# Start-up loads of the first projection step split into halves and spread over the SP and ACT queues, with the bias-line transfers moved later in the block-load loop

A Trainium2 kernel in raw Bass, reviewed for correctness before it was run.

## The reference

~~~python
import math
import jax, jax.numpy as jnp
from jax import lax
import numpy as np
D_MODEL = 1024
BATCH = 1
SEQ = 512
DEPTH = 1
ATTN_HEADS = 8
ATTN_KV_HEADS = 2
HEAD_DIM = 64
ATTN_WIDTH = ATTN_HEADS * HEAD_DIM
WINDOW = 128
ATTN_BLOCK = 128
N_BUCKETS = 32
MAX_DISTANCE = 128
SSD_HEADS = 8
SSD_HEAD_DIM = 64
SSD_INNER = SSD_HEADS * SSD_HEAD_DIM
SSD_STATE = 128
SSD_GROUPS = 2
SSD_CONV = 4
SSD_CHUNK = 128
MIX_WIDTH = ATTN_WIDTH + SSD_INNER
PEER_HEADS = 8
N_KEYS = 128
N_EXPERTS = N_KEYS * N_KEYS
PEER_KEY_DIM = 256
PEER_HALF = PEER_KEY_DIM // 2
PEER_TOPK = 16
PEER_BLOCK = 128
EPS = 1e-6
KV_COLS = ATTN_KV_HEADS * HEAD_DIM
XBC_COLS = SSD_INNER + 2 * SSD_GROUPS * SSD_STATE
OFF_K = ATTN_WIDTH
OFF_V = OFF_K + KV_COLS
OFF_Z = OFF_V + KV_COLS
OFF_XBC = OFF_Z + SSD_INNER
OFF_DT = OFF_XBC + XBC_COLS
IN_COLS = OFF_DT + SSD_HEADS
kernel_name = 'hymba_swa_ssd_peer_block'
def rms_norm(x, w):
    xf = x.astype(jnp.float32)
    y = xf * lax.rsqrt(jnp.mean(xf * xf, axis=-1, keepdims=True) + EPS)
    return (y * w.astype(jnp.float32)).astype(x.dtype)
def t5_bucket(dist):
    n = jnp.maximum(dist, 0)
    max_exact = N_BUCKETS // 2
    nf = jnp.maximum(n, 1).astype(jnp.float32)
    large = max_exact + (jnp.log(nf / max_exact) / math.log(MAX_DISTANCE / max_exact)
                         * (N_BUCKETS - max_exact)).astype(jnp.int32)
    large = jnp.minimum(large, N_BUCKETS - 1)
    return jnp.where(n < max_exact, n, large)
def sliding_window_attention(q, k, v, sinks, rel_bias):
    b, s = q.shape[0], q.shape[1]
    nb = s // ATTN_BLOCK
    grp = ATTN_HEADS // ATTN_KV_HEADS
    qb = q.reshape(b, nb, ATTN_BLOCK, ATTN_KV_HEADS, grp, HEAD_DIM)
    def band(t):
        tp = jnp.pad(t, ((0, 0), (ATTN_BLOCK, 0), (0, 0), (0, 0)))
        tp = tp.reshape(b, nb + 1, ATTN_BLOCK, ATTN_KV_HEADS, HEAD_DIM)
        return jnp.concatenate([tp[:, :-1], tp[:, 1:]], axis=2)
    kb, vb = band(k), band(v)
    scores = jnp.einsum('bnqhgd,bnkhd->bnhgqk', qb, kb).astype(jnp.float32) * (HEAD_DIM ** -0.5)
    qi = jnp.arange(ATTN_BLOCK)[:, None]
    kj = jnp.arange(2 * ATTN_BLOCK)[None, :]
    dist = qi + ATTN_BLOCK - kj
    in_window = (dist >= 0) & (dist < WINDOW)
    key_pos = jnp.arange(nb)[:, None, None] * ATTN_BLOCK - ATTN_BLOCK + kj[None]
    valid = in_window[None] & (key_pos >= 0)
    bias = rel_bias[t5_bucket(dist)].astype(jnp.float32)
    bias = bias.transpose(2, 0, 1).reshape(ATTN_KV_HEADS, grp, ATTN_BLOCK, 2 * ATTN_BLOCK)
    scores = jnp.where(valid[None, :, None, None], scores + bias, -jnp.inf)
    sink = sinks.astype(jnp.float32).reshape(ATTN_KV_HEADS, grp)[:, :, None, None]
    m = jnp.maximum(jnp.max(scores, axis=-1, keepdims=True), sink)
    p = jnp.exp(scores - m)
    denom = jnp.sum(p, axis=-1, keepdims=True) + jnp.exp(sink - m)
    probs = (p / denom).astype(v.dtype)
    out = jnp.einsum('bnhgqk,bnkhd->bnqhgd', probs, vb)
    return out.reshape(b, s, ATTN_WIDTH)
def causal_depthwise_conv(x, w, bias):
    kw = w.shape[0]
    y = lax.conv_general_dilated(x, w[:, None, :], window_strides=(1,), padding=[(kw - 1, 0)],
                                 dimension_numbers=('NWC', 'WIO', 'NWC'),
                                 feature_group_count=x.shape[-1])
    return y + bias
def ssd_scan(x, dt, A, Bm, Cm):
    f32 = jnp.float32
    b, s, h, p = x.shape
    c = s // SSD_CHUNK
    L = SSD_CHUNK
    g = SSD_GROUPS
    r = h // g
    X = (x.astype(f32) * dt[..., None]).reshape(b, c, L, g, r, p)
    a = (dt * A).reshape(b, c, L, g, r).transpose(0, 3, 4, 1, 2)
    a_cum = jnp.cumsum(a, axis=-1)
    Bg = Bm.astype(f32).reshape(b, c, L, g, -1)
    Cg = Cm.astype(f32).reshape(b, c, L, g, -1)
    seg = a_cum[..., :, None] - a_cum[..., None, :]
    causal = jnp.tril(jnp.ones((L, L), dtype=bool))
    Lmat = jnp.where(causal, jnp.exp(jnp.where(causal, seg, 0.0)), 0.0)
    CB = jnp.einsum('bclgn,bcsgn->bgcls', Cg, Bg)
    y_diag = jnp.einsum('bgrcls,bcsgrp->bclgrp', CB[:, :, None] * Lmat, X)
    decay_to_end = jnp.exp(a_cum[..., -1:] - a_cum).transpose(0, 3, 4, 1, 2)
    states = jnp.einsum('bclgn,bclgrp->bcgrpn', Bg, X * decay_to_end[..., None])
    chunk_decay = jnp.exp(a_cum[..., -1]).transpose(3, 0, 1, 2)
    def step(h_prev, inp):
        st, dec = inp
        return h_prev * dec[..., None, None] + st, h_prev
    h0 = jnp.zeros((b, g, r, p, Bg.shape[-1]), f32)
    _, prev_states = lax.scan(step, h0, (states.transpose(1, 0, 2, 3, 4, 5), chunk_decay))
    decay_from_start = jnp.exp(a_cum).transpose(0, 3, 4, 1, 2)
    y_off = jnp.einsum('bclgn,cbgrpn->bclgrp', Cg, prev_states) * decay_from_start[..., None]
    return (y_diag + y_off).reshape(b, s, h, p)
def hybrid_mixer(xn, w_in, conv_w, conv_b, dt_bias, a_log, d_skip, ssd_norm_w, sinks, w_out, rel_bias):
    b, s, _ = xn.shape
    proj = xn @ w_in
    q = proj[..., :OFF_K].reshape(b, s, ATTN_HEADS, HEAD_DIM)
    k = proj[..., OFF_K:OFF_V].reshape(b, s, ATTN_KV_HEADS, HEAD_DIM)
    v = proj[..., OFF_V:OFF_Z].reshape(b, s, ATTN_KV_HEADS, HEAD_DIM)
    z = proj[..., OFF_Z:OFF_XBC]
    xbc = proj[..., OFF_XBC:OFF_DT]
    dt_raw = proj[..., OFF_DT:]
    attn_out = sliding_window_attention(q, k, v, sinks, rel_bias)
    xbc = jax.nn.silu(causal_depthwise_conv(xbc, conv_w, conv_b))
    xs = xbc[..., :SSD_INNER].reshape(b, s, SSD_HEADS, SSD_HEAD_DIM)
    Bm = xbc[..., SSD_INNER:SSD_INNER + SSD_GROUPS * SSD_STATE].reshape(b, s, SSD_GROUPS, SSD_STATE)
    Cm = xbc[..., SSD_INNER + SSD_GROUPS * SSD_STATE:].reshape(b, s, SSD_GROUPS, SSD_STATE)
    dt = jax.nn.softplus(dt_raw.astype(jnp.float32) + dt_bias.astype(jnp.float32))
    A = -jnp.exp(a_log.astype(jnp.float32))
    y = ssd_scan(xs, dt, A, Bm, Cm) + d_skip.astype(jnp.float32)[:, None] * xs.astype(jnp.float32)
    y = y.reshape(b, s, SSD_INNER) * jax.nn.silu(z.astype(jnp.float32))
    ssd_out = rms_norm(y, ssd_norm_w).astype(xn.dtype)
    return jnp.concatenate([attn_out, ssd_out], axis=-1) @ w_out
def peer(xn, w_query, sub_keys1, sub_keys2, expert_down, expert_up):
    f32 = jnp.float32
    b, s, d = xn.shape
    q = (xn @ w_query).reshape(b, s, PEER_HEADS, 2, PEER_HALF).astype(f32)
    s1 = jnp.einsum('bshk,nk->bshn', q[..., 0, :], sub_keys1.astype(f32))
    s2 = jnp.einsum('bshk,nk->bshn', q[..., 1, :], sub_keys2.astype(f32))
    v1, i1 = lax.top_k(s1, PEER_TOPK)
    v2, i2 = lax.top_k(s2, PEER_TOPK)
    cand = (v1[..., :, None] + v2[..., None, :]).reshape(b, s, PEER_HEADS, PEER_TOPK * PEER_TOPK)
    cand_idx = (i1[..., :, None] * N_KEYS + i2[..., None, :]).reshape(b, s, PEER_HEADS, PEER_TOPK * PEER_TOPK)
    top_s, pos = lax.top_k(cand, PEER_TOPK)
    idx = jnp.take_along_axis(cand_idx, pos, axis=-1)
    gates = jax.nn.softmax(top_s, axis=-1)
    nblk = s // PEER_BLOCK
    def to_blocks(t):
        return t.reshape((b, nblk, PEER_BLOCK) + t.shape[2:]).swapaxes(0, 1)
    def eval_block(args):
        xb, ib, gb = args
        u = expert_down[ib]
        pre = jnp.einsum('bthkd,btd->bthk', u, xb).astype(f32)
        act = (jax.nn.gelu(pre, approximate=False) * gb).astype(xb.dtype)
        return jnp.einsum('bthk,bthkd->btd', act, expert_up[ib])
    out = lax.map(eval_block, (to_blocks(xn), to_blocks(idx), to_blocks(gates)))
    return out.swapaxes(0, 1).reshape(b, s, d)
def setup_inputs(seed: int = 0) -> dict:
    key = jax.random.key(seed)
    ks = jax.random.split(key, 20)
    f32 = jnp.float32
    nrm = lambda k, shape, scale: (jax.random.normal(k, shape, f32) * scale)
    dt0 = jnp.exp(jax.random.uniform(ks[5], (DEPTH, SSD_HEADS), f32)
                  * (math.log(0.1) - math.log(0.001)) + math.log(0.001))
    return {
        'x': nrm(ks[0], (BATCH, SEQ, D_MODEL), 1.0),
        'norm_mix': 1.0 + nrm(ks[1], (DEPTH, D_MODEL), 0.05),
        'w_in': nrm(ks[2], (DEPTH, D_MODEL, IN_COLS), D_MODEL ** -0.5),
        'conv_w': nrm(ks[3], (DEPTH, SSD_CONV, XBC_COLS), SSD_CONV ** -0.5),
        'conv_b': nrm(ks[4], (DEPTH, XBC_COLS), 0.02),
        'dt_bias': dt0 + jnp.log(-jnp.expm1(-dt0)),
        'a_log': jnp.log(jax.random.uniform(ks[6], (DEPTH, SSD_HEADS), f32, 1.0, 16.0)),
        'd_skip': 1.0 + nrm(ks[7], (DEPTH, SSD_HEADS), 0.1),
        'ssd_norm_w': 1.0 + nrm(ks[8], (DEPTH, SSD_INNER), 0.05),
        'attn_sinks': nrm(ks[9], (DEPTH, ATTN_HEADS), 1.0),
        'w_out': nrm(ks[10], (DEPTH, MIX_WIDTH, D_MODEL), MIX_WIDTH ** -0.5),
        'rel_bias': nrm(ks[11], (N_BUCKETS, ATTN_HEADS), 0.5),
        'norm_ffn': 1.0 + nrm(ks[12], (DEPTH, D_MODEL), 0.05),
        'w_query': nrm(ks[13], (DEPTH, D_MODEL, PEER_HEADS * PEER_KEY_DIM), D_MODEL ** -0.5),
        'sub_keys1': nrm(ks[14], (DEPTH, N_KEYS, PEER_HALF), PEER_HALF ** -0.5),
        'sub_keys2': nrm(ks[15], (DEPTH, N_KEYS, PEER_HALF), PEER_HALF ** -0.5),
        'expert_down': nrm(ks[16], (DEPTH, N_EXPERTS, D_MODEL), D_MODEL ** -0.5),
        'expert_up': nrm(ks[17], (DEPTH, N_EXPERTS, D_MODEL), PEER_HEADS ** -0.5),
        'norm_final': 1.0 + nrm(ks[18], (D_MODEL,), 0.05),
    }
def reference(x, norm_mix, w_in, conv_w, conv_b, dt_bias, a_log, d_skip, ssd_norm_w, attn_sinks,
              w_out, rel_bias, norm_ffn, w_query, sub_keys1, sub_keys2, expert_down, expert_up,
              norm_final):
    h = x
    for l in range(DEPTH):
        h = h + hybrid_mixer(rms_norm(h, norm_mix[l]), w_in[l], conv_w[l], conv_b[l], dt_bias[l],
                             a_log[l], d_skip[l], ssd_norm_w[l], attn_sinks[l], w_out[l], rel_bias)
        h = h + peer(rms_norm(h, norm_ffn[l]), w_query[l], sub_keys1[l], sub_keys2[l],
                     expert_down[l], expert_up[l])
    return rms_norm(h, norm_final)
_drawn_inputs = setup_inputs
def setup_inputs(seed=0):
    import zlib
    import numpy as np
    out = dict(_drawn_inputs(seed))
    spreads = {}
    factors = {'attn_sinks': 3.907}
    for name, (base, spread) in spreads.items():
        noise = np.random.default_rng([zlib.crc32(name.encode()), seed]).standard_normal(out[name].shape)
        drawn = base * np.exp(spread * noise) if base else spread * noise
        out[name] = __import__('jax').numpy.asarray(drawn.astype(out[name].dtype))
    for name, factor in factors.items():
        out[name] = (out[name] * factor).astype(out[name].dtype)
    return out
~~~

## The kernel before

This version passed the check below.

Parts that the change does not touch are left out, as marked.

~~~python
import itertools
import math
from contextlib import ExitStack
import numpy as np
import concourse.bass as bass
from concourse import mybir
ALU = mybir.AluOpType
ACT = mybir.ActivationFunctionType
AX = mybir.AxisListType
F32 = mybir.dt.float32
I32 = mybir.dt.int32
U32 = mybir.dt.uint32
P = 128
D = 1024
KT = D // P
SEQ = 512
NT = SEQ // P
HEADS, KV_HEADS, HD = 8, 2, 64
WINDOW = 128
N_BUCKETS, MAX_DISTANCE = 32, 128
SH, SP, SN, SG = 8, 64, 128, 2
SR = SH // SG
CONV = 4
XBC = SH * SP + 2 * SG * SN
NXB = XBC // P
PH, NK, TOPK = 8, 128, 16
SLOTS = PH * TOPK
NS = 4 * SLOTS
NQ = 4 * PH
EPS = 1e-6
NEG = -1e30
LOWEST = -3.0e38
LW = 3 * P
RING = 5
VW = P + SH
S_VD = NXB
S_K = NXB + 1
S_Q = NXB + 2
STEPS = NXB + 6
NBLK = NXB + 9
HEAD_ORDER = (0, 1, 4, 5, 2, 3, 6, 7)
RING_E = 10
OUT_HEADS = 3
SHARE = 4
# ... lines 45 to 48 left out
LAST_IN_RING = [max((i for i in range(n) if ring_slot(i) == ring_slot(n)), default=None) for n in range(NBLK)]
LOADS_IN_RING = [1 + sum(ring_slot(i) == ring_slot(n) for i in range(n)) for n in range(NBLK)]
def by_dve(s):
    return s < OUT_HEADS * TOPK and s % SHARE == SHARE - 1
DVE_DONE = list(itertools.accumulate(int(by_dve(s)) for s in range(NS)))
PE_DONE = [s + 1 - DVE_DONE[s] for s in range(NS)]
GROUPS = []
# ... lines 56 to 58 left out
N_BEFORE = {s0: i for i, (s0, _) in enumerate(itertools.chain(*GROUPS))}
GROUP_OF = [i for i, (_, _n) in enumerate(itertools.chain(*GROUPS)) for _ in range(_n)]
def layer(nc, x, x_t, w_in_blocks, w_vd, norm_mix, conv_w, conv_b, dt_bias, a_log, d_skip, ssd_norm_w, sinks, w_out,
          rel_bias, bucket_line, norm_ffn, w_query, keys1_t, keys2_t, experts_du, norm_final, out):
    line_dram = nc.dram_tensor("line_scratch", (P, HEADS * LW), F32, kind="Internal").ap()
    with ExitStack() as ctx:
        def sb(name, shape, dt=F32):
            return ctx.enter_context(nc.sbuf_tensor(name, shape, dt))
        SEMS = {}
        def sem(name):
            if name not in SEMS:
                SEMS[name] = ctx.enter_context(nc.semaphore(name))
# ... lines 71 to 75 left out
        def slot(i, n=1, of=arena):
            return of[:, i * D:(i + n) * D]
        xnT = slot(0, 4).rearrange("p (t k c) -> p t k c", t=NT, k=KT)
        ring = slot(4, RING).rearrange("p (s k c) -> p s k c", s=RING, k=KT)
        PAD = CONV - 1
        xraw = arena[:, 9 * D:9 * D + NXB * (SEQ + PAD)].rearrange("p (j t) -> p j t", j=NXB)
# ... lines 82 to 142 left out
        keysT = found[:, 1792:2048].rearrange("p (s n) -> p s n", s=2)
        ident = sb("ident", [P, P])
        tri = sb("tri", [P, P])
        ones = sb("ones", [P, P])
        state = sb("state", [P, 512])
        wn = sb("wn", [P, 512])
        wmix = sb("wmix", [P, KT])
        rb = sb("rb", [N_BUCKETS + 1, HEADS])
        hrow = sb("hrow", [P, 4, SH])
        ss = sb("ss", [P, 16])
        dtv = sb("dtv", [P, 8, NT * SH])
        sm = sb("sm", [P, 12, SH])
        iota16i = sb("iota16i", [P, TOPK], I32)
        sq = sb("sq", [P, 8])
        rz = sb("rz", [P, 2, NT])
        ps = [ctx.enter_context(nc.psum_tensor(f"ps{i}", [P, 512], F32)) for i in range(8)]
        B_XS, B_BC, B_SEG, B_OFF, B_ACUM, B_ATT, B_SUM = 2, 3, (4, 5), 4, 5, (6, 7), 6
        MIX_BANKS = [(0, 1), (3, 3), (3, 3), (3, 3)]
        XT_BANKS = [(1, 1), (0, 2), (0, 2), (0, 2)]
        def step_bank(n):
            return n % 4 if n < NXB else (n - S_K) % 2
        def z_bank(t):
            return 0 if t else 1
        def out_bank(c, b):
            return b if c == 0 else 2 * b
        def query_bank(q):
            return 1 if q < 2 or q % 2 == 0 else 3
        def acc(t, b):
            return ps[4 + 2 * (t % 2) + b]
        def heads(z):
            return z.rearrange("p (h c) -> p h c", h=SH)
        def per_head(z):
            return z.unsqueeze(2).to_broadcast([P, SH, SP])
        block = ctx.enter_context(nc.Block())
        def link(eng, ins, name, count):
            count[name] = count.get(name, 0) + 1
            ins.then_inc(sem(name), 1)
            eng.wait_ge(sem(name), count[name])
        LOADS = {}
        @block.sync
        def _(sp):
            def block_in(n):
                sp.dma_start(ring[:, ring_slot(n)], w_in_blocks[n].rearrange("p (k c) -> p k c", k=KT)
                             ).then_inc(sem(f"ring{ring_slot(n)}"), 16)
            for t in range(NT):
                sp.dma_start(xnT[:, t], x_t[t].rearrange("p (k c) -> p k c", k=KT)).then_inc(sem(f"xt_in{t}"), 16)
                if t == 0:
                    sp.dma_start(wmix[:], norm_mix).then_inc(sem("wmix_in"), 16)
                    block_in(0)
            block_in(1)
            for t in range(NT):
                sp.dma_start(h[:, t, :], x[0, t * P:(t + 1) * P, :]).then_inc(sem(f"x_in{t}"), 16)
            sp.dma_start(buckets, bucket_line).then_inc(sem("line_in"), 16)
            sp.dma_start(rb[0:N_BUCKETS, :], rel_bias).then_inc(sem("line_in"), 16)
            for n in range(2, NBLK):
                if n >= RING:
                    sp.wait_ge(sem("step_ps"), steps_through(LAST_IN_RING[n]))
                block_in(n)
                if n == 2:
                    sp.dma_start(cw, conv_w).then_inc(sem("conv_in"), 16)
                    sp.dma_start(cb, conv_b).then_inc(sem("conv_in"), 16)
                if n == 4:
                    sp.dma_start(w_vd_sb, w_vd.rearrange("p (k c) -> p k c", k=KT)).then_inc(sem("wvd_in"), 16)
                    for i, row in enumerate((dt_bias, a_log, d_skip, sinks)):
                        sp.dma_start(hrow[:, i, :], row.to_broadcast([P, SH])).then_inc(sem("rows_in"), 16)
                    sp.dma_start(wn[:], ssd_norm_w.to_broadcast([P, 512])).then_inc(sem("rows_in"), 16)
                    sp.dma_start(keysT[:, 0, :], keys1_t).then_inc(sem("keys_in"), 16)
                    sp.dma_start(keysT[:, 1, :], keys2_t).then_inc(sem("keys_in"), 16)
                if n == 6:
                    sp.wait_ge(sem("line_done"), 1)
                    spread = bass.AP(line_dram.tensor, 0, [[LW, HEADS], [HEADS * LW, P], [1, LW]])
                    sp.dma_start(spread, line.unsqueeze(1).to_broadcast([HEADS, P, LW])).then_inc(sem("line_out"), 16)
                if n == 9:
                    sp.wait_ge(sem("line_out"), 16)
                    skew = bass.AP(line_dram.tensor, P - 1, [[HEADS * LW - 1, P], [LW, HEADS], [1, 2 * P]])
                    sp.dma_start(bias, skew).then_inc(sem("bias_in"), 16)
                if n == 11:
                    sp.dma_start(wo, w_out.rearrange("(k p) c -> p k c", p=P)).then_inc(sem("wo_in"), 16)
                if n == 12:
                    sp.dma_start(early_w, norm_ffn.to_broadcast([P, D])).then_inc(sem("early_w_in"), 16)
                if n == 14:
                    for q in range(2):
                        sp.dma_start(w_head[q], w_query[q].rearrange("p (k j c) -> p k j c", k=KT, j=2)
                                     ).then_inc(sem(f"wq_in{q}"), 16)
            sp.wait_ge(sem("z_ps"), NT)
            for q in (2, 3):
                sp.dma_start(w_head[q], w_query[q].rearrange("p (k j c) -> p k j c", k=KT, j=2)).then_inc(sem(f"wq_in{q}"), 16)
            sp.wait_ge(sem("wo_half"), 4)
            sp.wait_ge(sem("row_free"), PE_DONE[TOPK - 1])
            for j in range(2):
                sp.dma_start(w_head[4][:, :, j, :], w_query[4].rearrange("p (k j c) -> p k j c", k=KT, j=2)[:, :, j, :]
                             ).then_inc(sem("wq_in4"), 16)
            sp.wait_ge(sem("wo_half"), 2 * NT)
            for q in range(5, PH):
                sp.dma_start(w_head[q], w_query[q].rearrange("p (k j c) -> p k j c", k=KT, j=2)
                             ).then_inc(sem(f"wq_in{q}"), 16)
            sp.dma_start(w_ffn, norm_ffn.to_broadcast([P, D])).then_inc(sem("wffn_in"), 16)
            sp.dma_start(w_fin, norm_final.rearrange("o (k c) -> o k c", k=KT).to_broadcast([P, KT, P])
                         ).then_inc(sem("wffn_in"), 16)
            for t in range(NT):
                for b in range(2):
                    sp.wait_ge(sem("final_ready"), 2 * t + b + 1)
                    half = slice(512 * b, 512 * b + 512)
                    sp.dma_start(out[0, t * P:(t + 1) * P, half], xn2[t % 2][:, half]).then_inc(sem(f"stored{t}"), 16)
            for t in range(NT):
                sp.wait_ge(sem(f"stored{t}"), 32)
        @block.gpsimd
        def _(gp):
            n = {}
            g = nc.gpsimd
            link(gp, gp.memset(ones[:], 1.0), "const", n)
            link(gp, gp.affine_select(out=ident[:], in_=ones[:], compare_op=ALU.is_equal, fill=0.0, base=0,
                                      pattern=[[-1, P]], channel_multiplier=1), "const", n)
            link(gp, gp.affine_select(out=tri[:], in_=ones[:], compare_op=ALU.is_ge, fill=0.0, base=0,
                                      pattern=[[1, P]], channel_multiplier=-1), "const", n)
            link(gp, gp.iota(iota16i[:], pattern=[[1, TOPK]], base=0, channel_multiplier=0), "const", n)
            for j in range(NXB):
                link(gp, gp.memset(xraw[:, j, 0:PAD], 0.0), "const", n)
            LOADS["const"] = n["const"]
            def skip(c):
                gp.wait_ge(sem("nat_sb"), 2 * c + 1)
# ... lines 264 to 303 left out
                        gp.wait_ge(sem("row_free"), PE_DONE[user])
                gp.indirect_dma_start(rows[b], None, experts_du, bass.IndirectOffsetOnAxis(
                    ap=idx[:, (q // PH) % 2, q % PH * TOPK + i:q % PH * TOPK + i + 1], axis=0)
                    ).then_inc(sem(f"row{b}"), 16)
            skip(0)
            gate(0)
            state_decay(1)
            skip(1)
            add_off(1)
            skip(2)
            gate(1)
            state_decay(2)
            add_off(2)
            gather(0)
            gate(2)
            gather(1)
            skip(3)
            gather(2)
            gather(5)
            add_off(3)
            gather(3)
            gather(7)
            gate(3)
            gather(10)
            gather(4)
            gather(6)
            gather(8)
            gather(9)
            gather(11)
            gather(12)
            gather(13)
            gather(14)
            gather(15)
            gather(16)
            gather(17)
            gather(18)
            gather(19)
            for s in range(20, NS):
                gather(s)
        @block.scalar
        def _(act):
            n = {}
            def copy(o, i, name, func=ACT.Copy, **kw):
                link(act, nc.scalar.activation(o, i, func, **kw), name, n)
            for t in range(NT):
                act.wait_ge(sem(f"x_in{t}"), 16)
                copy(slot(19), h[:, t, :], "sq_x", ACT.Square, accum_out=ss[:, t:t + 1])
            act.wait_ge(sem("x_rms"), 1)
            act.wait_ge(sem("const"), LOADS["const"])
            for t in range(NT):
                copy(r_diag[:, t, :], ident[:], "r_diag", scale=ss[:, 8 + t:9 + t])
            act.wait_ge(sem("r_ps"), 1)
            copy(r_all, ps[5][:], "r_all")
            act.wait_ge(sem("line_ps"), 1)
            copy(line, ps[4][0:HEADS, 0:LW], "line_done")
            act.wait_ge(sem("conv_in"), 32)
            for j in range(NXB):
                act.wait_ge(sem("conv_done"), j + 1)
                copy(xconv[:, j, :], xconv[:, j, :], "conv_act", ACT.Silu, bias=cb[:, j:j + 1])
            def values():
                act.wait_ge(sem("dt_taken"), 2)
                for t in range(NT):
                    copy(v_sb[:, t, :], ps[6 + t // 2][:, t % 2 * VW:t % 2 * VW + P], "v_out", scale=ss[:, 8 + t:9 + t])
            def dt_exps():
                act.wait_ge(sem("dt_abs"), 1)
                copy(dtv[:, 2, :], dtv[:, 1, :], "dt_exp", ACT.Exp, scale=-1.0)
                copy(hrow[:, 1, :], hrow[:, 1, :], "dt_exp", ACT.Exp)
            def gates_z(t):
                act.wait_ge(sem("z_ps"), t + 1)
                act.wait_ge(sem("rz_ready"), 1)
                copy(zs[t], ps[z_bank(t)][:], "z_tanh", ACT.Tanh, scale=rz[:, 0, t:t + 1])
            def ssd_start(c):
                act.wait_ge(sem("acum_ps"), c + 1)
                if c:
                    act.wait_ge(sem("seg_sb"), SH * c)
                if c > 1:
                    act.wait_ge(sem("off_read"), c - 1)
                    act.wait_ge(sem("state_dec"), c - 1)
                copy(sm[:, 0, :], ps[B_ACUM][:, 0:8], "acum_sb")
                copy(sm[:, 1, :], ps[B_ACUM][:, 0:8], "decays", ACT.Exp)
                copy(sm[:, 2, :], ps[B_ACUM][:, 8:16], "decays", ACT.Exp)
                act.wait_ge(sem("nat_ps"), c + 1)
                if c:
                    act.wait_ge(sem("xdt"), c)
                    act.wait_ge(sem("y_skip"), c)
                    act.wait_ge(sem("state_ps"), c)
                    if c > 1:
                        act.wait_ge(sem("y_off"), c - 1)
                copy(xs, ps[B_XS][:], "nat_sb")
# ... lines 393 to 448 left out
            def group(s0, n_slots):
                part = slice(s0 % 16, s0 % 16 + n_slots)
                act.wait_ge(sem("dots"), s0 + n_slots)
                nc.scalar.activation(gel[:, part], pre[:, part], ACT.Gelu).then_inc(sem("gelu"), 1)
# ... lines 453 to 547 left out
            for q in range(OUT_HEADS, NQ):
                t, r = divmod(q, PH)
                for s0, n_slots in GROUPS[q]:
                    group(s0, n_slots)
                    done = s0 + n_slots - q * TOPK
                    if done == 8 and t and r == 0:
                        final_squares(t - 1)
                    if done == 8 and t + 1 < NT and r == 4:
                        squared(t + 1)
                    if done == 12:
                        if q + 2 < NQ:
                            query(q + 2)
                        if q + 1 < NQ:
                            exp_gates(q + 1)
                    if done == 16:
                        if q + 2 < NQ:
                            keyed(q + 2)
                        if t + 1 < NT and r == 5:
                            transposed(t + 1, 0)
                            transposed(t + 1, 1)
            final_squares(NT - 1)
        @block.vector
        def _(dve):
            n = {}
            v = nc.vector
            def go(ins, name="dve_step"):
                link(dve, ins, name, n)
            def rms(o, i, over, name):
                cols = o.shape[1]
                m, t = sq[:, 0:cols], sq[:, 4:4 + cols]
                go(v.tensor_scalar(m, i, over, EPS, ALU.mult, ALU.add))
                go(v.tensor_scalar(t.bitcast(I32), m.bitcast(I32), 1, None, ALU.logical_shift_right))
                go(v.tensor_scalar(o.bitcast(I32), t.bitcast(I32), -1.0, float(0x5f3759df), ALU.mult, ALU.add))
                if cols == 1:
                    go(v.tensor_scalar(m, m, -0.5, None, ALU.mult))
                for step in range(3):
                    last = name if step == 2 else "dve_step"
                    if cols == 1:
                        go(v.scalar_tensor_tensor(t, o, m, o, ALU.mult, ALU.mult))
                        go(v.scalar_tensor_tensor(o, t, 1.5, o, ALU.add, ALU.mult), last)
                    else:
                        go(v.tensor_tensor(t, o, m, ALU.mult))
                        go(v.tensor_tensor(t, t, o, ALU.mult))
                        go(v.tensor_scalar(t, t, -0.5, 1.5, ALU.mult, ALU.add))
                        go(v.tensor_tensor(o, o, t, ALU.mult), last)
            go(v.memset(rb[N_BUCKETS:N_BUCKETS + 1, :], 1.0), "rb_ones")
            dve.wait_ge(sem("wmix_in"), 16)
            for t in range(NT):
                dve.wait_ge(sem(f"xt_in{t}"), 16)
                for b in range(2):
                    four = xnT[:, t, 4 * b:4 * b + 4, :]
                    go(v.tensor_tensor(four, four, wmix[:, 4 * b:4 * b + 4].unsqueeze(2).to_broadcast([P, 4, P]),
                                       ALU.mult), "xT_sb")
            dve.wait_ge(sem("sq_x"), NT)
            rms(ss[:, 8:12], ss[:, 0:4], 1.0 / D, "x_rms")
            dve.wait_ge(sem("r_all"), 1)
            go(v.tensor_scalar(rz[:, 0, :], ss[:, 8:12], 0.5, None, ALU.mult), "rz_ready")
            go(v.scalar_tensor_tensor(rz[:, 1, :], rz[:, 0, :], 1.0 / 512, rz[:, 0, :], ALU.mult, ALU.mult))
            def z_product(t):
                dve.wait_ge(sem("z_tanh"), t + 1)
                go(v.scalar_tensor_tensor(zs[t], zs[t], 1.0, ps[z_bank(t)][:], ALU.add, ALU.mult), "z_taken")
            def projected(n_step, o):
                dve.wait_ge(sem("step_ps"), n_step + 1)
                go(v.tensor_tensor(o, ps[step_bank(n_step)][:], r_all, ALU.mult), "proj_out")
            for j in range(NXB):
                projected(j, xraw[:, j, PAD:])
                if j == 0:
                    dve.wait_ge(sem("conv_in"), 32)
                    dve.wait_ge(sem("const"), LOADS["const"])
                go(v.tensor_scalar(xconv[:, j, :], xraw[:, j, 0:SEQ], cw[:, 0, j:j + 1], None, ALU.mult))
                for k in range(1, CONV):
                    go(v.scalar_tensor_tensor(xconv[:, j, :], xraw[:, j, k:k + SEQ], cw[:, k, j:j + 1], xconv[:, j, :],
                                              ALU.mult, ALU.add), "conv_done" if k == CONV - 1 else "dve_step")
            u, ab, ex, s, s2, accum, dt, a = (dtv[:, i, :] for i in range(8))
            as4 = lambda z: z.rearrange("p (t h) -> p t h", t=NT)
            def time_steps():
                dve.wait_ge(sem("rows_in"), 80)
                dve.wait_ge(sem("step_ps"), S_VD + 1)
                br = lambda i: hrow[:, i, :].unsqueeze(1).to_broadcast([P, NT, SH])
                for b in range(2):
                    raw = ps[6 + b][:, 0:2 * VW].rearrange("p (t c) -> p t c", t=2)[:, :, P:VW]
                    go(v.tensor_tensor(as4(u)[:, 2 * b:2 * b + 2, :], raw,
                                       ss[:, 8 + 2 * b:10 + 2 * b].unsqueeze(2).to_broadcast([P, 2, SH]), ALU.mult),
                       "dt_taken")
                go(v.tensor_tensor(as4(u), as4(u), br(0), ALU.add))
                go(v.tensor_scalar(s, u, -1.0, None, ALU.mult))
                go(v.tensor_tensor(ab, u, s, ALU.max), "dt_abs")
                dve.wait_ge(sem("dt_exp"), 2)
                go(v.tensor_scalar(s, ex, 2.0, None, ALU.add))
                go(v.reciprocal(s2, s))
                go(v.tensor_tensor(s, ex, s2, ALU.mult))
                go(v.tensor_tensor(s2, s, s, ALU.mult))
                TERMS = 9
                go(v.memset(accum, 1.0 / (2 * TERMS - 1)))
                for k in range(TERMS - 2, -1, -1):
# ... lines 643 to 705 left out
            def scores(c, part):
                k0 = 0 if c else P
                if c and part == 0:
                    dve.wait_ge(sem("pv_ps"), c)
                if c == 0 and part == 0:
                    dve.wait_ge(sem("bias_in"), 16)
                dve.wait_ge(sem("score_ps"), 2 * c + part + 1)
# ... lines 713 to 731 left out
            def add_projection(c, b):
                dve.wait_ge(sem("wo_half"), 2 * c + b + 1)
                half = slice(512 * b, 512 * b + 512)
                go(v.tensor_tensor(h[:, c, half], h[:, c, half], ps[out_bank(c, b)][:], ALU.add), "h_mixed")
            def norm_ffn_tile(t, weights):
# ... lines 737 to 800 left out
            def dots(s0, n_slots):
                for s in range(s0, s0 + n_slots):
                    dve.wait_ge(sem(f"row{s % RING_E}"), 16 * (s // RING_E + 1))
                    down = rows[s % RING_E][:, 0:D]
                    v.tensor_tensor_reduce(down, down, xn2[s // SLOTS % 2], 1.0, 0.0, ALU.mult, ALU.add,
                                           pre[:, s % 16:s % 16 + 1]).then_inc(sem("dots"), 1)
                    if s == s0 and s and by_dve(s - 1):
                        add_row(s - 1)
            def gates(s0, n_slots):
                q = s0 // TOPK
                part = slice(s0 % 16, s0 % 16 + n_slots)
                if s0 % TOPK == 0:
                    dve.wait_ge(sem("gate_exp"), q + 1)
# ... lines 814 to 817 left out
            def finish(t):
# ... lines 819 to 822 left out
                for b in range(2):
                    half = slice(512 * b, 512 * b + 512)
                    quarter = lambda z: z.rearrange("p (k c) -> p k c", k=4)
                    go(v.scalar_tensor_tensor(quarter(final[:, half]), quarter(acc(t, b)[:]), ss[:, 15:16],
# ... lines 827 to 913 left out
            search_halves(3)
            dots(32, 4)
            gates(32, 4)
            add_projection(2, 1)
            search_sums(3)
            dots(36, 4)
            gates(36, 4)
            search_indices(3)
            dots(40, 4)
            gates(40, 4)
            add_projection(3, 0)
            dots(44, 4)
            gates(44, 4)
            search_halves(4)
            for q in range(OUT_HEADS, NQ):
                t, r = divmod(q, PH)
                for s0, n_slots in GROUPS[q]:
                    dots(s0, n_slots)
                    gates(s0, n_slots)
                    done = s0 + n_slots - q * TOPK
                    if q == OUT_HEADS and done == 4:
                        add_projection(NT - 1, 1)
                    if done == 4 and q + 1 < NQ:
                        search_sums(q + 1)
                    if done == 8 and q + 1 < NQ:
                        search_indices(q + 1)
                    if done == 12 and r == 0 and t:
                        finish(t - 1)
                    if done == 16 and q + 2 < NQ:
                        search_halves(q + 2)
                    if done == 12:
                        if r == 4 and t + 1 < NT:
                            if t == 0:
                                dve.wait_ge(sem("wffn_in"), 32)
                            norm_ffn_tile(t + 1, w_ffn)
            finish(NT - 1)
        @block.tensor
        def _(pe):
            mm = nc.tensor.matmul
            pe.wait_ge(sem("const"), LOADS["const"])
            def project_tile(t):
                for k in range(KT):
                    if k % 4 == 0:
                        pe.wait_ge(sem("xT_sb"), 2 * t + k // 4 + 1)
                    last = mm(ps[0][:, t * P:(t + 1) * P], ring[:, 0, k, :], xnT[:, t, k, :],
                              start=(k == 0), stop=(k == KT - 1))
                return last
            def project(n_step):
                bank = ps[step_bank(n_step)]
                b = n_step if n_step < S_VD else n_step - 1
                pe.wait_ge(sem(f"ring{ring_slot(b)}"), 16 * LOADS_IN_RING[b])
                if n_step >= S_K:
                    pe.wait_ge(sem("proj_out"), n_step - S_K + (5 if n_step < S_K + 2 else 7))
                elif n_step >= 4:
                    pe.wait_ge(sem("proj_out"), n_step - 3)
                for k in range(KT):
                    last = mm(bank[:].rearrange("p (t c) -> p t c", t=NT), ring[:, ring_slot(b), k, :], xnT[:, :, k, :], start=(k == 0), stop=(k == KT - 1))
                last.then_inc(sem("step_ps"), 1)
            def project_z(t):
                if t == 0:
                    for i in range(4):
                        pe.wait_ge(sem(f"ring{ring_slot(NXB + 5 + i)}"), 16 * LOADS_IN_RING[NXB + 5 + i])
                    pe.wait_ge(sem("proj_out"), NXB + 4)
                elif t == 1:
                    pe.wait_ge(sem("h_mixed"), 1)
                else:
                    pe.wait_ge(sem("z_taken"), t)
                for i in range(4):
                    for k in range(KT):
                        last = mm(ps[z_bank(t)][:, i * P:(i + 1) * P], xnT[:, t, k, :],
                                  ring[:, ring_slot(NXB + 5 + i), k, :], start=(k == 0), stop=(k == KT - 1))
                last.then_inc(sem("z_ps"), 1)
            def project_values():
                pe.wait_ge(sem("wvd_in"), 16)
                for t in range(NT):
                    for k in range(KT):
                        last = mm(ps[6 + t // 2][:, t % 2 * VW:(t % 2 + 1) * VW], xnT[:, t, k, :],
                                  w_vd_sb[:, k, :], start=(k == 0), stop=(k == KT - 1))
                last.then_inc(sem("step_ps"), 1)
            a = dtv[:, 7, :]
            def ssd_start(c):
                tc = slice(c * P, (c + 1) * P)
                ac = a[:, c * SH:(c + 1) * SH]
                if c == 0:
                    pe.wait_ge(sem("conv_act"), NXB)
                    pe.wait_ge(sem("a_ready"), 1)
                else:
                    pe.wait_ge(sem("seg_sb"), SH * c)
                    pe.wait_ge(sem("diag_read"), c)
# ... lines 1003 to 1027 left out
            def ssd_off(c):
                tc = slice(c * P, (c + 1) * P)
                pe.wait_ge(sem("seg_sb"), SH * c + SR)
                pe.wait_ge(sem("state_ready"), c)
# ... lines 1032 to 1048 left out
            def scores(c, part):
# ... lines 1050 to 1055 left out
                else:
                    pe.wait_ge(sem("mixA_ready"), c)
                tc = slice(c * P, (c + 1) * P)
                k0 = 0 if c else P
                for j in range(2):
                    for kv in range(KV_HEADS):
                        half = slice(HD * kv, HD * kv + HD)
                        last = mm(ps[B_ATT[kv]][:, j * 256 + k0:j * 256 + 256], qkT[half, 1 + 2 * part + j, tc],
                                  qkT[half, 0, c * P - P + k0:(c + 1) * P], start=True, stop=True)
# ... lines 1065 to 1087 left out
            def turn_mix(c, part):
                pe.wait_ge(sem(("mixA_ready", "mixS_ready")[part]), c + 1)
                if c == 0 and part == 0:
                    pe.wait_ge(sem("proj_out"), NXB + 5)
                elif c == 0:
                    pe.wait_ge(sem("z_taken"), 1)
                elif c == 1 and part:
                    pe.wait_ge(sem("cb_ready"), NT)
                else:
# ... lines 1097 to 1101 left out
            def out_piece(c, b, k):
                if k == 0:
                    pe.wait_ge(sem("mixT_sb"), 2 * c + 2)
                    if c == 0:
                        pe.wait_ge(sem("wo_in"), 16)
                    elif c == 1 and b == 0:
                        pe.wait_ge(sem("z_taken"), NT)
                    elif c == 1:
# ... lines 1110 to 1143 left out
                    for k in range(KT):
                        last = mm(ps[query_bank(q)][:, j * P:(j + 1) * P], w[:, k, j, :], xn2T[:, k, :],
                                  start=(k == 0), stop=(k == KT - 1))
                last.then_inc(sem("q_ps"), 1)
            def keyed(q):
                pe.wait_ge(sem("q_sb"), q + 1)
                if q == 0:
                    pe.wait_ge(sem("keys_in"), 32)
                for j in range(2):
                    last = mm(ps[query_bank(q)][:, 256 + j * P:256 + (j + 1) * P], qT[:, q % 2, j, :], keysT[:, j, :],
                              start=True, stop=True)
                last.then_inc(sem("s_ps"), 1)
            def expert(s):
                t = s // SLOTS
                pe.wait_ge(sem("diag"), PE_DONE[s])
                if s % SLOTS == 0:
                    if t == 0:
                        pe.wait_ge(sem("off_read"), NT - 1)
                        pe.wait_ge(sem("seg_sb"), SH * NT)
                    elif t == 1:
                        pe.wait_ge(sem("mixT_sb"), 2 * NT)
                    else:
                        pe.wait_ge(sem("final_ready"), 2 * (t - 1))
                up = rows[s % RING_E][:, D:2 * D]
                for b in range(2):
                    last = mm(acc(t, b)[:], diag(s), up[:, b * 512:(b + 1) * 512],
                              start=(s % SLOTS == 0), stop=False, skip_group_check=True)
                    if b == 0 and s % SLOTS == SLOTS - 1:
                        last.then_inc(sem("acc_half"), 1)
                last.then_inc(sem("row_free"), 1)
            def experts(s0, n_slots):
                for s in range(s0, s0 + n_slots):
                    if not by_dve(s):
                        expert(s)
            def pieces(first, end):
                for i in range(first, end):
                    out_piece(1 + i // TOPK, i % TOPK // KT, i % KT)
            def add_residual(t):
                pe.wait_ge(sem("h_mixed"), 2 * t + 2)
                if t == 0:
                    pe.wait_ge(sem("row_added"), DVE_DONE[-1])
                for b in range(2):
                    mm(acc(t, b)[:], ident[:], h[:, t, b * 512:(b + 1) * 512], start=False, stop=False,
                       skip_group_check=True)
            pe.wait_ge(sem("ring0"), 16)
            project_tile(0)
            project_tile(1)
            project_tile(2)
            project_tile(3).then_inc(sem("step_ps"), 1)
            project(1)
            project(2)
            pe.wait_ge(sem("r_diag"), NT)
            mm(ps[5][:], ones[:], r_diag.rearrange("p t c -> p (t c)"), start=True, stop=True).then_inc(sem("r_ps"), 1)
            pe.wait_ge(sem("line_in"), 32)
            pe.wait_ge(sem("rb_ones"), 1)
            mm(ps[4][0:HEADS, 0:LW], rb[:], buckets, start=True, stop=True).then_inc(sem("line_ps"), 1)
            for n_step in range(3, NXB):
                project(n_step)
            project_values()
            project(S_K)
            project(S_Q)
            project(S_Q + 1)
            project(S_Q + 2)
            project(S_Q + 3)
            ssd_start(0)
            scores(0, 0)
            ssd_segments(0)
            scores(0, 1)
            project_z(0)
            ssd_diagonal(0)
            turn_probs(0, 0)
            ssd_state(0)
            turn_probs(0, 1)
            turn_probs(0, 2)
            ssd_start(1)
            turn_probs(0, 3)
            attend(0)
            turn_mix(0, 1)
            ssd_segments(1)
            turn_mix(0, 0)
            scores(1, 0)
            out_half(0, 0)
            ssd_off(1)
            scores(1, 1)
            ssd_diagonal(1)
            ssd_state(1)
            out_half(0, 1)
            turn_probs(1, 0)
            project_z(1)
# ... lines 1233 to 1307 left out
            for q in range(OUT_HEADS, NQ):
                t, r = divmod(q, PH)
                for s0, n_slots in GROUPS[q]:
                    experts(s0, n_slots)
                    done = s0 + n_slots - q * TOPK
                    if done == 8 and r == PH - 1:
                        add_residual(t)
                    if done == 8 and q + 2 < NQ:
                        query(q + 2)
                    if done == 12 and q + 2 < NQ:
                        keyed(q + 2)
                    if done == 12 and r == 5 and t + 1 < NT:
                        transpose_normed(t + 1, 0)
                        transpose_normed(t + 1, 1)
# ... lines 1322 to 1335 left out
def kernel(**inputs):
# ... lines 1337 to 1354 left out
    host = {
        "x": g["x"], "x_t": g["x"][0].reshape(NT, P, KT, P).transpose(0, 3, 2, 1).reshape(NT, P, KT * P), "w_in_blocks": _np.stack([by_rows(w[:, c]) for c in cols]), "w_vd": by_rows(w[:, v_dt]),
        "norm_mix": g["norm_mix"][0].reshape(KT, P).T,
        "conv_w": g["conv_w"][0].reshape(CONV, NXB, P).transpose(2, 0, 1), "conv_b": g["conv_b"][0].reshape(NXB, P).T,
        "dt_bias": g["dt_bias"],
# ... lines 1360 to 1368 left out
    for name, a in host.items():
        a = _np.ascontiguousarray(a)
        arrays[f"in_{name}_dram"] = a
        args.append(nc.dram_tensor(f"in_{name}_dram", a.shape, _mybir.dt.from_np(a.dtype), kind="ExternalInput").ap())
    out = nc.dram_tensor("out_0_dram", (1, SEQ, D), F32, kind="ExternalOutput").ap()
# ... lines 1374 to 1377 left out
~~~

## The change

The change shortens the time to the first matmul. The first tile of transposed x and the first weight block are each loaded in two halves, so that DVE can scale and PE can multiply the first four k-slices while the rest is still arriving. The weight block and the mixer norm weights are issued from the idle ACT queue, leaving SP free for the x tiles. The bias line's spread and skew transfers move from block loads 6 and 9 to 7 and 11, so that SP waits less on them.

~~~diff
--- before.py
+++ after.py
@@ -183,13 +183,14 @@
         def _(sp):
             def block_in(n):
                 sp.dma_start(ring[:, ring_slot(n)], w_in_blocks[n].rearrange("p (k c) -> p k c", k=KT)
                              ).then_inc(sem(f"ring{ring_slot(n)}"), 16)
-            for t in range(NT):
+            for b in range(2):
+                part = slice(4 * b, 4 * b + 4)
+                sp.dma_start(xnT[:, 0, part], x_t[0].rearrange("p (k c) -> p k c", k=KT)[:, part]
+                             ).then_inc(sem("xt_in0"), 16)
+            for t in range(1, NT):
                 sp.dma_start(xnT[:, t], x_t[t].rearrange("p (k c) -> p k c", k=KT)).then_inc(sem(f"xt_in{t}"), 16)
-                if t == 0:
-                    sp.dma_start(wmix[:], norm_mix).then_inc(sem("wmix_in"), 16)
-                    block_in(0)
             block_in(1)
             for t in range(NT):
                 sp.dma_start(h[:, t, :], x[0, t * P:(t + 1) * P, :]).then_inc(sem(f"x_in{t}"), 16)
             sp.dma_start(buckets, bucket_line).then_inc(sem("line_in"), 16)
@@ -207,17 +208,16 @@
                         sp.dma_start(hrow[:, i, :], row.to_broadcast([P, SH])).then_inc(sem("rows_in"), 16)
                     sp.dma_start(wn[:], ssd_norm_w.to_broadcast([P, 512])).then_inc(sem("rows_in"), 16)
                     sp.dma_start(keysT[:, 0, :], keys1_t).then_inc(sem("keys_in"), 16)
                     sp.dma_start(keysT[:, 1, :], keys2_t).then_inc(sem("keys_in"), 16)
-                if n == 6:
+                if n == 7:
                     sp.wait_ge(sem("line_done"), 1)
                     spread = bass.AP(line_dram.tensor, 0, [[LW, HEADS], [HEADS * LW, P], [1, LW]])
                     sp.dma_start(spread, line.unsqueeze(1).to_broadcast([HEADS, P, LW])).then_inc(sem("line_out"), 16)
-                if n == 9:
+                if n == 11:
                     sp.wait_ge(sem("line_out"), 16)
                     skew = bass.AP(line_dram.tensor, P - 1, [[HEADS * LW - 1, P], [LW, HEADS], [1, 2 * P]])
                     sp.dma_start(bias, skew).then_inc(sem("bias_in"), 16)
-                if n == 11:
                     sp.dma_start(wo, w_out.rearrange("(k p) c -> p k c", p=P)).then_inc(sem("wo_in"), 16)
                 if n == 12:
                     sp.dma_start(early_w, norm_ffn.to_broadcast([P, D])).then_inc(sem("early_w_in"), 16)
                 if n == 14:
@@ -344,8 +344,12 @@
         def _(act):
             n = {}
             def copy(o, i, name, func=ACT.Copy, **kw):
                 link(act, nc.scalar.activation(o, i, func, **kw), name, n)
+            first = w_in_blocks[0].rearrange("p (k c) -> p k c", k=KT)
+            act.dma_start(ring[:, 0, 0:4], first[:, 0:4]).then_inc(sem("first_in"), 16)
+            act.dma_start(wmix[:], norm_mix).then_inc(sem("wmix_in"), 16)
+            act.dma_start(ring[:, 0, 4:], first[:, 4:]).then_inc(sem("ring0"), 16)
             for t in range(NT):
                 act.wait_ge(sem(f"x_in{t}"), 16)
                 copy(slot(19), h[:, t, :], "sq_x", ACT.Square, accum_out=ss[:, t:t + 1])
             act.wait_ge(sem("x_rms"), 1)
@@ -592,10 +596,10 @@
                         go(v.tensor_tensor(o, o, t, ALU.mult), last)
             go(v.memset(rb[N_BUCKETS:N_BUCKETS + 1, :], 1.0), "rb_ones")
             dve.wait_ge(sem("wmix_in"), 16)
             for t in range(NT):
-                dve.wait_ge(sem(f"xt_in{t}"), 16)
                 for b in range(2):
+                    dve.wait_ge(sem(f"xt_in{t}"), 16 * b + 16 if t == 0 else 16)
                     four = xnT[:, t, 4 * b:4 * b + 4, :]
                     go(v.tensor_tensor(four, four, wmix[:, 4 * b:4 * b + 4].unsqueeze(2).to_broadcast([P, 4, P]),
                                        ALU.mult), "xT_sb")
             dve.wait_ge(sem("sq_x"), NT)
@@ -954,8 +958,10 @@
             def project_tile(t):
                 for k in range(KT):
                     if k % 4 == 0:
                         pe.wait_ge(sem("xT_sb"), 2 * t + k // 4 + 1)
+                        if t == 0 and k:
+                            pe.wait_ge(sem("ring0"), 16)
                     last = mm(ps[0][:, t * P:(t + 1) * P], ring[:, 0, k, :], xnT[:, t, k, :],
                               start=(k == 0), stop=(k == KT - 1))
                 return last
             def project(n_step):
@@ -1184,9 +1190,9 @@
                     pe.wait_ge(sem("row_added"), DVE_DONE[-1])
                 for b in range(2):
                     mm(acc(t, b)[:], ident[:], h[:, t, b * 512:(b + 1) * 512], start=False, stop=False,
                        skip_group_check=True)
-            pe.wait_ge(sem("ring0"), 16)
+            pe.wait_ge(sem("first_in"), 16)
             project_tile(0)
             project_tile(1)
             project_tile(2)
             project_tile(3).then_inc(sem("step_ps"), 1)
~~~

## The check

The check is the build for the chip, then a run in the instruction-level simulator with its race detector on. The run must end, and the outputs must be finite and agree with the reference within bounds. The ways it can end:

A. it passes
B. a data race: two accesses to the same memory (SBUF, PSUM or DRAM) that nothing orders, a PSUM bank conflict among them
C. a semaphore race: a wait that different increments can meet, or an increment or clear that is not ordered with a wait and can change what the wait sees
D. deadlock or hang: instructions wait on each other for ever, whether the build finds the cycle, the simulator stops, or the run times out
E. NaN or inf turns up in an output or on the way
F. wrong values: finite, but they differ from the reference by more than the check allows
G. a read of memory that was never written or still holds another tile's data, or an access out of bounds
H. the build refuses the kernel: no space, an operand or instruction that the hardware rules do not allow, or a check of the builder such as low-precision accumulation
I. the chip stops the program with an error

## The review, before the run

**Least trusted: `xt_in0`.** SP now issues two DMAs back to back:

`sp.dma_start(xnT[:, 0, part], ...).then_inc(sem("xt_in0"), 16)` for `b` = 0 and 1.

There is no wait between them. DVE then waits `16 * b + 16 if t == 0 else 16`, which is 16 before the first half and 32 before the second.

The total is 32, so nothing hangs, and the wait for 32 is sound because only both DMAs together reach it. The wait for 16 is not sound. The Trainium skill's page "DMA: Bandwidth & Descriptors" says that a DMA's 16 is up to sixteen separate +1s from engines that finish independently. It also says that two in-flight DMAs on one semaphore can fill each other's count.

For example, 10 increments from half 0 plus 6 from half 1 make 16. DVE then runs its in-place multiply on `xnT[:, 0, 0:4, :]` while part of that half is still being written. Sharing the SP queue does not repair this, since the same page denies FIFO completion per issuing engine.

The code shown avoids this pattern elsewhere. `x_in{t}`, the other `xt_in{t}`, `wq_in{q}` and `row{b}` keep separate semaphores. Shared ones such as `line_in` (32), `conv_in` (32) and `rows_in` (80) are waited on only at their full total. A detector that checks which increments can satisfy a wait should object at DVE's first `xt_in0` wait. If it looked only at memory, the same fault would appear as a data race on `xnT`.

**First weight block.** ACT loads `ring[:, 0, 0:4]` under `first_in` and `ring[:, 0, 4:]` under `ring0`. PE waits `first_in` 16 before tile 0. It waits `ring0` 16 at `k == 4`, before any read of slices 4 to 7. The two halves have separate semaphores, so both waits are exact.

**`ring0` over later trips.** Block 0 still contributes exactly 16, so `16 * LOADS_IN_RING[b]` stays right. The next load of slot 0 comes from SP after `step_ps`. PE raises `step_ps` only after it has passed the `ring0` wait. The second increment is therefore ordered after the first wait, although it comes from another queue.

**`wmix`.** There is one DMA of 16 and one DVE wait for 16. Only the issuing engine changed. Safe.

**Tiles 1 to 3 of x.** Each has its own semaphore and one load. Waiting for 16 twice inside the `b` loop is harmless.

**`xT_sb`.** DVE still raises it twice per tile, so PE's `2 * t + k // 4 + 1` is unchanged.

**Deadlock.** ACT issues its three DMAs before any wait. At `n == 7` SP waits for `line_done`. That needs PE steps 0 to 2, `r_diag` and `line_in`, and all their loads were issued earlier. At `n == 11` the `line_out` wait depends only on the spread DMA. The remaining projections do not need `bias_in`; DVE waits for it first in `scores(0, 0)`. No cycle found.

**Bias and `wo` ordering.** The skew DMA still follows `wait_ge(sem("line_out"), 16)`, which orders it after the DRAM scratch write. `wo` stays at `n == 11`, behind that same wait. Moving the reads of `line` later could expose an alias in the omitted layout, but SP passes the `line_out` wait before issuing `bias`, `wo` and `early_w`. Small risk.

**Shapes and numerics.** Both halves are `[P, 4, 128]` slices of matching views and together cover all eight k-slices. No arithmetic or accumulation order changes. `first_in` is one more semaphore. The build has no visible reason to refuse.

The remaining route to a pass is a detector that treats same-queue DMA completions as ordered.

Chances: A 16%, B 9%, C 70%, D 1%, E 1%, F 1%, G 1%, H 1%, I 0%.

Forecast: C.

## The result

The version failed with a semaphore race.

~~~text
SemaphoreRace: DVE (I-4383) waits for semaphore $100 xt_in0 >= 16, which can be met by SP (I-52) (incremented it to 16) and also by SP (I-53) (incremented it to 32): on hardware the wait may pass after either.
~~~

## The repair

A later version passed the same check. Against the failing version:

~~~diff
--- before.py
+++ after.py
@@ -181,19 +181,19 @@
         LOADS = {}
         @block.sync
         def _(sp):
             def block_in(n):
                 sp.dma_start(ring[:, ring_slot(n)], w_in_blocks[n].rearrange("p (k c) -> p k c", k=KT)
                              ).then_inc(sem(f"ring{ring_slot(n)}"), 16)
             for b in range(2):
                 part = slice(4 * b, 4 * b + 4)
                 sp.dma_start(xnT[:, 0, part], x_t[0].rearrange("p (k c) -> p k c", k=KT)[:, part]
-                             ).then_inc(sem("xt_in0"), 16)
+                             ).then_inc(sem(("first_x", "xt_in0")[b]), 16)
             for t in range(1, NT):
                 sp.dma_start(xnT[:, t], x_t[t].rearrange("p (k c) -> p k c", k=KT)).then_inc(sem(f"xt_in{t}"), 16)
             block_in(1)
             for t in range(NT):
                 sp.dma_start(h[:, t, :], x[0, t * P:(t + 1) * P, :]).then_inc(sem(f"x_in{t}"), 16)
             sp.dma_start(buckets, bucket_line).then_inc(sem("line_in"), 16)
             sp.dma_start(rb[0:N_BUCKETS, :], rel_bias).then_inc(sem("line_in"), 16)
             for n in range(2, NBLK):
                 if n >= RING:
@@ -592,19 +592,19 @@
                     else:
                         go(v.tensor_tensor(t, o, m, ALU.mult))
                         go(v.tensor_tensor(t, t, o, ALU.mult))
                         go(v.tensor_scalar(t, t, -0.5, 1.5, ALU.mult, ALU.add))
                         go(v.tensor_tensor(o, o, t, ALU.mult), last)
             go(v.memset(rb[N_BUCKETS:N_BUCKETS + 1, :], 1.0), "rb_ones")
             dve.wait_ge(sem("wmix_in"), 16)
             for t in range(NT):
                 for b in range(2):
-                    dve.wait_ge(sem(f"xt_in{t}"), 16 * b + 16 if t == 0 else 16)
+                    dve.wait_ge(sem("first_x" if t + b == 0 else f"xt_in{t}"), 16)
                     four = xnT[:, t, 4 * b:4 * b + 4, :]
                     go(v.tensor_tensor(four, four, wmix[:, 4 * b:4 * b + 4].unsqueeze(2).to_broadcast([P, 4, P]),
                                        ALU.mult), "xT_sb")
             dve.wait_ge(sem("sq_x"), NT)
             rms(ss[:, 8:12], ss[:, 0:4], 1.0 / D, "x_rms")
             dve.wait_ge(sem("r_all"), 1)
             go(v.tensor_scalar(rz[:, 0, :], ss[:, 8:12], 0.5, None, ALU.mult), "rz_ready")
             go(v.scalar_tensor_tensor(rz[:, 1, :], rz[:, 0, :], 1.0 / 512, rz[:, 0, :], ALU.mult, ALU.mult))
             def z_product(t):
~~~

## Which parts matter

Each of these was run through the same check:

- only the part of the repair at lines 190 to 190 (from `).then_inc(sem("xt_in0"), 16)`) of the failing version: deadlocked ("DeadlockException: Deadlock detected! / simulate(): machine quiescent with 6 timeline(s) still parked — deadlock: /   core 0 I-169: parked on SemWait { wait: SyncWait { sync_type: semaphore, id: 143, ant_name: Some("nat_sb"), wait_mode: sem_ge_imm, wait_value: Some(1), wait_reg: None }, receive_overhead_ns: 8 }")
- only the part of the repair at lines 601 to 601 (from `dve.wait_ge(sem(f"xt_in{t}"), 16 * b + 16 if t == 0 else 16)`) of the failing version: deadlocked ("DeadlockException: Deadlock detected! / simulate(): machine quiescent with 22 timeline(s) still parked — deadlock: /   core 0 I-169: parked on SemWait { wait: SyncWait { sync_type: semaphore, id: 142, ant_name: Some("nat_sb"), wait_mode: sem_ge_imm, wait_value: Some(1), wait_reg: None }, receive_overhead_ns: 8 }")

## Why

**The fault.** The change splits the first tile of transposed x into two loads, and both raise one semaphore. SP issues them back to back, for `b` = 0 and 1, each ending in `).then_inc(sem("xt_in0"), 16)`, with no wait between them. DVE then waits `dve.wait_ge(sem(f"xt_in{t}"), 16 * b + 16 if t == 0 else 16)`. At `t` = 0 that is 16 before the first half and 32 before the second.

The wait for 32 is sound, because only both loads together reach 32. The wait for 16 is not. The tool names that wait: `xt_in0 >= 16` can be met by SP I-52, which took the count to 16, and also by SP I-53, which took it to 32. The only wait on `xt_in0` for 16 is the one at `t` = 0, `b` = 0. I-52 and I-53 are therefore the two half loads.

The Trainium skill's page "DMA: Bandwidth & Descriptors" gives the arithmetic. A DMA's 16 is a count of engines that finish independently, and two DMAs in flight on one semaphore can fill each other's count. If eight engines have finished both halves and the other eight have finished neither, the count is already 16. DVE would then multiply `xnT[:, 0, 0:4, :]` in place while part of that half has not landed.

**The repair.** It has two lines, and they work only as a pair.

- SP's line gives each half its own semaphore: `sem(("first_x", "xt_in0")[b])`.
- DVE's line waits for `first_x` at `t + b == 0` and for `xt_in{t}` otherwise, always for 16.

Each semaphore now receives exactly one load of 16, so reaching 16 means that this load has landed. This cures the fault. It does not merely silence the check, since no other increment can meet either wait.

**The runs of single parts.** Each half of the repair alone deadlocks.

- With only SP's line, SP at the start of its program raises `first_x` by 16 and `xt_in0` by 16. SP's later loop starts at `t` = 1, so nothing more reaches `xt_in0`. DVE, in its loop after `wmix_in`, passes the wait for 16 and then waits for 32 for ever.
- With only DVE's line, SP still raises `xt_in0` twice and nothing raises `first_x`. DVE stops at its first wait in the loop.

Both messages print I-169 parked on `nat_sb` for 1, without naming its engine; among the code printed, that is GpSimd's wait in `skip(0)`. By the code this is a consequence. DVE raises `x_rms` only after the stuck loop. ACT waits for `x_rms` before it can reach `copy(xs, ps[B_XS][:], "nat_sb")`. GpSimd therefore waits for ACT, and ACT waits for DVE.

**What has nothing to do with it.** The repair leaves the rest of the change as it was, and the later version passed. That covers the weight block and `wmix` on the ACT queue, `first_in` and `ring0`, the moves to `n == 7` and `n == 11`, and the `wo` load.

**Not settled.** The message concerns the semaphore only. No run shows DVE actually reading a half-landed tile, or wrong output from it. A coarser cure, waiting for 32 before both halves, follows from the same arithmetic but was not run.

## On a chip

It could do harm on a chip: DVE could scale part of the first x tile before its data landed, giving stale or unscaled values. This rests on the skill page on DMA, which reports stale reads on trn2 when two DMAs in flight shared one semaphore; this kernel was not run on a chip.

## The review in hindsight

The review was right, in both letter and place. The deciding step was to ask which increments could make up the first threshold: "10 increments from half 0 plus 6 from half 1 make 16". It also refused the excuse that both loads leave from SP. It separated the sound wait for 32 from the unsound wait for 16, and the wait for 16 is the one that the tool named.

One supporting remark is inaccurate. It lists `wq_in{q}` among the semaphores that are kept separate, but the code raises `wq_in4` from two loads, in the loop over `j`. The wait on `wq_in4` is not printed, so whether it asks for the full total could not be read off. The forecast did not depend on this.

Its route to a pass was "a detector that treats same-queue DMA completions as ordered". The message closes that route: I-52 and I-53 are both SP loads, and the tool still counts either one as able to meet the wait.

## What to carry to other kernels

When one load is split into pieces so that work can start earlier, give each piece its own semaphore, or wait only for the full total. A partial threshold on a semaphore shared by DMAs in flight does not tell which piece has landed, even when one queue issues them in order. Change the increments and the waits together: in the runs above, either side of the repair alone deadlocked.
